# A change to a kernel

A Trainium2 kernel in raw Bass. Each change is traced through the code before it is run; then its result is given, and at the end why.

## The inputs

From the reference program:

~~~python
D_MODEL = 2048
BATCH = 1
SEQ = 256
DEPTH = 1
DEC_BATCH = 8
DEC_SEQ = 8
PAST_LEN = 2048
PAGE_SIZE = 128
SSM_WIDTH = 1024
SSM_GROUP_SIZE = 16
SSM_GROUPS = SSM_WIDTH // SSM_GROUP_SIZE
SSM_STATE = 64
DT_MIN = 0.001
DT_MAX = 0.1
HEAD_DIM = 128
HEADS_PER_GROUP = 4
WINDOWS = (128, 512, 2048)
DILATIONS = (1, 4, 16)
N_DIL_GROUPS = len(WINDOWS)
N_ATTN_HEADS = N_DIL_GROUPS * HEADS_PER_GROUP
QKV_WIDTH = N_ATTN_HEADS * HEAD_DIM
ATTN_OUT_WIDTH = HEADS_PER_GROUP * HEAD_DIM
ATTN_Q_BLOCK = 128
IN_SPLITS = (SSM_WIDTH, SSM_WIDTH + QKV_WIDTH, SSM_WIDTH + 2 * QKV_WIDTH,
             SSM_WIDTH + 3 * QKV_WIDTH, SSM_WIDTH + 3 * QKV_WIDTH + D_MODEL)
IN_WIDTH = SSM_WIDTH + 3 * QKV_WIDTH + 2 * D_MODEL
PEER_HEADS = 8
PEER_N_KEYS = 128
PEER_EXPERTS = PEER_N_KEYS ** 2
PEER_TOPK = 16
PEER_HALF_DIM = 128
PEER_QUERY_DIM = 2 * PEER_HALF_DIM
PEER_TOKEN_BLOCK = 128
DEEPNORM_ALPHA = (2.0 * DEPTH) ** 0.25
DEEPNORM_BETA = (8.0 * DEPTH) ** -0.25
LN_EPS = 1e-5
~~~

The reference program's inputs, by name, type and shape:

~~~text
x_prompt: float32 [1, 256, 2048]
x_sample: float32 [8, 8, 2048]
cache_kv_w128: float32 [8, 128, 2, 4, 128]
cache_kv_w512: float32 [8, 512, 2, 4, 128]
cache_kv_w2048: float32 [8, 2048, 2, 4, 128]
state_ssm: float32 [8, 64, 64, 2]
w_in: float32 [2048, 9728]
ssm_log_dt: float32 [64]
ssm_a_re: float32 [64, 64]
ssm_a_im: float32 [64, 64]
ssm_b_re: float32 [64, 64, 16]
ssm_b_im: float32 [64, 64, 16]
ssm_c_re: float32 [64, 16, 64]
ssm_c_im: float32 [64, 16, 64]
ssm_d: float32 [1024]
ssm_w_glu: float32 [1024, 1024]
w_branch_ssm: float32 [1024, 2048]
w_branch_attn: float32 [512, 2048]
w_out: float32 [2048, 2048]
ln1_g: float32 [2048]
ln1_b: float32 [2048]
peer_w_q: float32 [2048, 2048]
peer_sub_keys_1: float32 [128, 128]
peer_sub_keys_2: float32 [128, 128]
peer_u: float32 [16384, 2048]
peer_v: float32 [16384, 2048]
ln2_g: float32 [2048]
ln2_b: float32 [2048]
~~~

## The kernel

This version passes the check below. Parts that the changes do not touch are left out, as marked.

~~~python
from contextlib import ExitStack, contextmanager
import numpy as np
import concourse.bass as bass
from concourse import mybir
F32 = mybir.dt.float32
I32 = mybir.dt.int32
U32 = mybir.dt.uint32
ALU = mybir.AluOpType
ACT = mybir.ActivationFunctionType
AX = mybir.AxisListType
P = 128
D = 2048
KT = D // P
SEQ = 256
NB, NS = 8, 8
SAMPLE = NB * NS
T = SEQ + SAMPLE
PT = SEQ // P
HALF = D // 2
WS = 1024
QUADS = WS // P
# ... lines 22 to 24 left out
HD = 128
NG, NJ = 3, 4
WINDOWS, DILS = (128, 512, 2048), (1, 4, 16)
NHEAD = NG * NJ
QKV_TILES = 3 * NHEAD
CLASSES = (1, 4, NS)
CBLK = sum(CLASSES)
PAIRS = NJ // 2
# ... lines 33 to 40 left out
PH, PK, PTOP = 8, 128, 16
EXPERTS = PH * PTOP
# ... lines 43 to 54 stand in the diff
ROUND = 1.5 * 2.0 ** 23
TWO_PI_HI = 6.28125
TWO_PI_LO = 2.0 * float(np.pi) - TWO_PI_HI
PI_SAFE = 3.1415925
RING = 4
WSLOT = KT * P
# ... lines 61 to 70 left out
N_X = QUADS + QKV_TILES
# ... lines 72 to 75 left out
A_Q = A_OUT + KT
A_ALL = A_Q + KT
# ... lines 78 to 84 stand in the diff
QPARTS = KT // 2
A_DOTS = [4, 4, 4, 3, 3] + [3, 2] * 5 + [3] + [1] * 12 + [0] * 4
A_ADDS = [0, 0, 0, 2, 2] + [2, 3] * 5 + [2] + [1] * 16
U_TO = [A_PRE + sum(A_DOTS[:i + 1]) for i in range(SLOTS_B)]
# ... lines 89 to 95 stand in the diff
HEAD_EVAC = [max(N_SSM, N_SSM - O_FILL + PER_HEAD * (j + 1)) for j in range(NJ)]
assert HEAD_EVAC[PAIRS - 1] == N_SSM and HEAD_EVAC[-1] == N_X
SLOTS = 12
assert FILLS == SLOTS
# ... lines 100 to 102 left out
        self.eng, self.sem, self.done, self.base, self.i, self.per = eng, sem, 0, 0, None, 0
    def link(self, ins):
        self.done += 1
        ins.then_inc(self.sem, 1)
        if self.i is None:
            self.eng.wait_ge(self.sem, self.done)
        else:
            self.eng.wait_ge(self.sem, self.i * self.per + self.done)
# ... lines 111 to 118 left out
class Region:
    def __init__(self, arena, lo, hi):
        self.arena, self.at, self.hi = arena, lo, hi
    def take(self, *shape):
        n = int(np.prod(shape))
        lo = self.at
        self.at += n + n % 2
        assert self.at <= self.hi, (self.at, self.hi, shape)
        v = self.arena[:, lo:lo + n]
        if len(shape) > 1:
            c = "abcd"[:len(shape)]
            v = v.rearrange(f"p ({' '.join(c)}) -> p {' '.join(c)}", **dict(zip(c[1:], shape[1:])))
        return v
def spread(ap, dim, n):
    shape = list(ap.shape)
    return ap.unsqueeze(dim).to_broadcast(shape[:dim] + [n] + shape[dim:])
def layer_kernel(nc, A, O):
    with ExitStack() as ctx:
        COLS = 53200
        arena = ctx.enter_context(nc.sbuf_tensor("arena", [P, COLS], F32))
        ps = ctx.enter_context(nc.psum_tensor("ps", [P, 8, 512], F32))
        def sem(name):
            return ctx.enter_context(nc.semaphore(name))
        r = Region(arena, 0, COLS)
        xT = r.take(KT, T)
        ring = r.take(RING, WSLOT)
        ident = r.take(P)
        lo_qkv = r.at
        qkv = r.take(QKV_TILES, T)
        lo_g = r.at
# ... lines 149 to 152 left out
        hi_rot = r.at
# ... lines 154 to 160 left out
        lo_m = r.at
# ... lines 162 to 209 left out
        ptn = r.take(NG, SAMPLE)
        osamp = r.take(P)
        assert r.at <= lo_fin
        def at(lo, *shape):
# ... lines 214 to 229 stand in the diff
        lo_h = lo_acc + D
# ... lines 231 to 237 stand in the diff
        hT_a = r.take(KT, SAMPLE)
        q_a = r.take(HALF)
        qT_a = r.take(2 * PAIRED, P)
        x_a = r.take(HALF)
# ... lines 242 to 245 left out
        m_a = r.take(HALF)
        mT_a = r.take(KT, SAMPLE)
        g1_a, b1_a = r.take(HALF), r.take(HALF)
        mT = at(lo_m, KT, SEQ)
# ... lines 250 to 265 stand in the diff
        v16 = r.take(2, PTOP)
        i16 = r.take(2, PTOP)
        if16 = r.take(2, PTOP)
        t16 = r.take(PTOP)
        p16 = r.take(PTOP)
# ... lines 271 to 292 stand in the diff
        x_in = [sem(f"x_in_{c}") for c in range(4)]
        small_in = sem("ssm_small_in")
# ... lines 295 to 297 left out
        idx_ready = sem("expert_indices")
        b_in, c_in = sem("b_in"), sem("c_in")
        bb_ready, bt_done, bt_ready = sem("b_scaled"), sem("b_transposed"), sem("b_staged")
        cc_ready = sem("c_staged")
        bu_ready, bu_free = sem("bu_ready"), sem("bu_free")
        rotx_ready, magx_ready = sem("rotx_ready"), sem("magx_ready")
        h_ready, y_done, fin_done = sem("h_ready"), sem("y_done"), sem("final_copied")
        ypre_ready, g_ready = sem("ypre_ready"), sem("gelu_ready")
# ... lines 306 to 316 left out
        o_done, o_ready = sem("attended"), sem("attention_out")
        os_ready = sem("sample_attention_staged")
        sg_ready, merged = sem("gates_sigmoid"), sem("merged")
        ln_in = sem("ln1_in")
        resid, mean_done, cent, sq_ready, var_done = (
            sem("residual"), sem("mean"), sem("centred"), sem("squared"), sem("variance"))
        rv_ready, rs_ready, nrm, h_done = sem("rv"), sem("rsqrt"), sem("normed"), sem("h_feature")
        qh_ready, psc_done, sx_ready = sem("query_staged"), sem("subkey_scores"), sem("scores_out")
# ... lines 325 to 328 left out
        stat_in, stat_done = sem("half_statistics"), sem("statistics_joined")
        a_sq, a_rt = sem("sample_variance"), sem("sample_rsqrt")
# ... lines 331 to 344 stand in the diff
            eng.sem_inc(passed, 1)
        def slot(k):
            return ring[:, k, :].rearrange("p (k m) -> p k m", m=P)
        block = ctx.enter_context(nc.Block())
        @block.sync
        def _(sp):
            def load(k, src, cols=WSLOT):
                sp.dma_start(ring[:, k, 0:cols], src).then_inc(wsem[k], 16)
# ... lines 353 to 402 left out
            def stream(lo, hi):
                assert (hi - lo) % RING == 0 and lo % RING == 0
                with sp.Fori(0, (hi - lo) // RING) as i:
                    for k in range(RING):
                        sp.wait_ge(used, i * RING + (lo - RING + k + 1))
                        load(k, A["w"][i * RING + (lo + k)])
            stream(N_GLU + RING, N_GLU + A_BS)
            sp.wait_ge(o_ready, 3 * PAIRS)
            for dst, name in ((x_a, "x_halves"), (g1_a, "g1_halves"), (b1_a, "b1_halves")):
                sp.dma_start(dst, A[name]).then_inc(a_in, 16)
            sp.wait_ge(stored, (NJ + 1) * 16)
# ... lines 414 to 420 stand in the diff
                for c in range(2):
                    sp.dma_start(htok_a[hh * SAMPLE:(hh + 1) * SAMPLE, c * HALF:(c + 1) * HALF],
                                 h_a[c * SAMPLE:(c + 1) * SAMPLE, :]).then_inc(packed, 16)
            stream(N_GLU + A_Q + RING, N_B)
            for n in range(N_B, N_MERGE):
                sp.wait_ge(used, n - RING + 1)
# ... lines 427 to 430 left out
            stream(N_MERGE, N_OUT + RING)
# ... lines 432 to 451 stand in the diff
                    ins = pe.matmul(out, lhs(k), rhs(k), start=(k == 0), stop=(k == n - 1))
                return ins
            for n in range(N_PRE):
                pe.wait_ge(wsem[n % RING], 16 * (n // RING + 1))
# ... lines 456 to 463 left out
            def tile(kind, x, parts=(0, 1)):
                m = SSM_AT[kind, x]
                n = N_PRE + m
                if 0 in parts:
                    pe.wait_ge(wsem[n % RING], 16 * (n // RING + 1))
                    pe.wait_ge(evac, n - 1)
                s = slot(n % RING)
                for t in range(min(parts) * KT // 2, (max(parts) + 1) * KT // 2):
                    ins = pe.matmul(ps[:, n % 2, 0:T], s[:, t, :], xT[:, t, :], start=(t == 0), stop=(t == KT - 1))
                if 1 in parts:
                    ins.then_inc(used, 1)
# ... lines 475 to 480 left out
            def b_u(q, j):
# ... lines 482 to 484 left out
                for part in range(2):
                    for i in (j, j + 1):
                        lo = 32 * i
# ... lines 488 to 491 left out
            def c_h(q, j):
# ... lines 493 to 495 left out
                for part in range(2):
                    for i in (j, j + 1):
                        lo = 32 * i
# ... lines 499 to 505 left out
            for q in range(QUADS):
                last = q + 1 == QUADS
                tile("head", 2 * q)
# ... lines 509 to 515 left out
                    tile("head", 2 * q + 1, (0,))
                    b_u(q + 1, 0)
                    tile("head", 2 * q + 1, (1,))
# ... lines 519 to 644 left out
            def halves(bank, lhs, chunk, first):
                for b in range(2):
                    for c in range(2):
                        ins = pe.matmul(ps[c * SAMPLE:(c + 1) * SAMPLE, bank + b, :], lhs,
                                        chunk[:, c * HALF + b * 512:c * HALF + (b + 1) * 512],
                                        start=first, stop=True, skip_group_check=True)
                return ins
# ... lines 652 to 752 left out
            def merge_tile(i, k):
                p = 4 * (k % 2)
                def at(t):
                    n = 3 * k + t
                    pe.wait_ge(wsem[n % RING], i * (3 * 16) + 16 * (N_B // RING + n // RING + 1))
                    return slot(n % RING)
# ... lines 759 to 771 left out
            def add_to_mean(t):
                pe.wait_ge(resid, t + RING + 1)
                return pe.matmul(ps[:, 4, 0:SEQ], onesm, xT[:, t, 0:SEQ], start=(t == 0), stop=(t == KT - 1),
                                 skip_group_check=True)
            pe.wait_ge(ln_in, 2 * 16)
            for t in range(KT):
# ... lines 778 to 780 left out
                matmuls(ps[:, k, 0:SEQ], lambda u: slot(k)[:, u, :], lambda u: mT[:, u, :], KT).then_inc(used, 1)
# ... lines 782 to 786 left out
            for t in range(KT):
                if t % 4 == 0:
# ... lines 789 to 804 stand in the diff
                pe.wait_ge(sx_ready, i * RING + (k + 1))
                for a in range(PT):
                    ins = pe.matmul(ps[:, 2 + p, a * PK:(a + 1) * PK], qh[:, p, a * P:(a + 1) * P],
                                    k12[:, p, :], start=(a == 0), stop=(a == PT - 1), skip_group_check=True)
                ins.then_inc(psc_done, 1)
            with pe.Fori(0, KT // RING) as i:
                for k in range(RING):
                    pe.wait_ge(wsem[k], i * 16 + (16 * (N_OUT // RING) + 16))
                    pe.wait_ge(qh_ready, i * RING + (k + 1))
                    matmuls(ps[:, k % 2, 0:SEQ], lambda t: slot(k)[:, t, :], lambda t: xT[:, t, 0:SEQ],
                            KT).then_inc(used, 1)
# ... lines 816 to 859 stand in the diff
                act.sem_inc(s, n)
            act.wait_ge(small_in, 7 * 16)
            act.activation(s_dt, s_dt, ACT.Exp).then_inc(su_dt, 1)
            act.wait_ge(su_arg, 1)
            act.activation(mag, s_u, ACT.Exp).then_inc(su_act, 1)
# ... lines 865 to 1021 left out
            for i in range(KT):
                act.wait_ge(used, N_B + 3 * i + 2)
                act.wait_ge(merged, i + 1)
                b0 = 4 * (i % 2)
# ... lines 1026 to 1035 left out
            for c in range(4):
                act.wait_ge(cent, c + 1)
                act.activation(sq[:, 4 * c:4 * c + 4, :], xT[:, 4 * c:4 * c + 4, 0:SEQ], ACT.Square).then_inc(sq_ready, 1)
            act.wait_ge(rv_ready, 1)
            act.activation(rs, rv, ACT.Sqrt).then_inc(rs_ready, 1)
            for t in range(KT):
# ... lines 1042 to 1052 stand in the diff
                    act.wait_ge(used, i * RING + (N_OUT + k + 1))
                    act.wait_ge(psc_done, i * RING + (k + 1))
                    act.activation(qh[:, p, :], ps[:, p, 0:SEQ], ACT.Copy).then_inc(qh_ready, 1)
                    act.wait_ge(psc_done, i * RING + (k + 3))
# ... lines 1057 to 1080 stand in the diff
            chain = Chain(pool, poc)
            pool.wait_ge(su_rot, 1)
            def rotation(i, j):
                pool.wait_ge(h_ready, i * PER_QUAD + (j + 1))
# ... lines 1085 to 1138 left out
            def sample_rows(table, e, buf, sem_):
                off = bass.IndirectOffsetOnAxis(eidx_a[:, e:e + 1].bitcast(I32), 0)
# ... lines 1141 to 1145 left out
                sample_rows("peer_u", e, ub[e % URING], usem[e % URING])
            def sample_v(e):
                if e == 0:
                    pool.wait_ge(a_sx, 2)
                if e >= VA:
                    pool.wait_ge(va_used, e - VA + 1)
                sample_rows("peer_v", e, vb[e % VA], vsem[e % VA])
# ... lines 1153 to 1155 left out
            for i in range(SLOTS_B):
                for e in range(U_FROM[i], U_TO[i]):
# ... lines 1158 to 1200 stand in the diff
            TT, TS, STT = dve.tensor_tensor, dve.tensor_scalar, dve.scalar_tensor_tensor
            dve.wait_ge(su_dt, 1)
# ... lines 1203 to 1355 left out
            def refined_root():
                link(TT(lnr[:, 3:4], lnr[:, 2:3], lnr[:, 1:2], ALU.mult))
                link(TT(lnr[:, 3:4], lnr[:, 3:4], lnr[:, 1:2], ALU.mult))
                link(TS(lnr[:, 3:4], lnr[:, 3:4], -0.5, 1.5, ALU.mult, ALU.add))
                link(TT(lnr[:, 1:2], lnr[:, 1:2], lnr[:, 3:4], ALU.mult))
# ... lines 1361 to 1367 left out
            def half_norm(n, f, g, b, bank, out):
                dve.wait_ge(stat_done, n)
                link(dve.tensor_copy(bna, ps[:, bank, 0:2]))
                link(TT(lnr[:, 2:3], bna[:, 0:1], bna[:, 0:1], ALU.mult))
                link(TT(lnr[:, 2:3], bna[:, 1:2], lnr[:, 2:3], ALU.subtract))
                link(TS(lnr[:, 2:3], lnr[:, 2:3], EPS, None, ALU.add))
                dve.reciprocal(lnr[:, 0:1], lnr[:, 2:3]).then_inc(a_sq, 1)
                STT(halved(out), f, bna[:, 0:1], halved(g), ALU.subtract, ALU.mult)
                dve.wait_ge(a_rt, n)
# ... lines 1377 to 1382 stand in the diff
                ins = TT(joined[:, c * SAMPLE:(c + 1) * SAMPLE], ident[:, 0:SAMPLE], ident[:, SAMPLE:P], ALU.add)
            link(ins)
            link(TS(joined, joined, 0.5, None, ALU.mult))
            dve.wait_ge(a_sig, 2)
            dve.wait_ge(used, N_GLU + A_OUT)
# ... lines 1388 to 1391 left out
            dve.wait_ge(used, N_GLU + A_Q)
# ... lines 1393 to 1399 stand in the diff
                    for s in range(2):
                        ins = dve.max(v16[:, s, lo:lo + 8], sc2[:, s, :])
# ... lines 1402 to 1422 left out
                TS(ab[:, 0, :].bitcast(U32), p16.bitcast(U32), 4, None, ALU.logical_shift_right)
                link(TS(ab[:, 1, :].bitcast(U32), p16.bitcast(U32), PTOP - 1, None, ALU.bitwise_and))
                link(dve.tensor_copy(abf, ab.bitcast(U32)))
# ... lines 1426 to 1451 stand in the diff
                    dve.wait_ge(packed, 4 * 16)
                dve.wait_ge(usem[k], 16 * (e // URING + 1))
                dve.tensor_tensor_reduce(ub[k], ub[k], htok_a, 1.0, 0.0, ALU.mult, ALU.add,
                                         act_a[:, e:e + 1]).then_inc(ua_used, 1)
            def sample_add(e):
                if e % PTOP == 0:
                    one = slice(e, e + PTOP)
                    dve.wait_ge(a_gelu, e // PTOP + 1)
                    link(TT(wgt_a[:, one], gel_a[:, one], gate_a[:, one], ALU.mult))
                k = e % VA
                dve.wait_ge(vsem[k], 16 * (e // VA + 1))
                if e:
                    dve.wait_ge(va_used, e)
                    STT(acc_a, vb[k], wgt_a[:, e:e + 1], acc_a, ALU.mult, ALU.add).then_inc(va_used, 1)
                else:
                    TS(acc_a, vb[k], wgt_a[:, 0:1], None, ALU.mult).then_inc(va_used, 1)
            def sample_steps(i):
                if i < PAIRED - 2:
                    sample_topk(i + 2)
# ... lines 1471 to 1477 stand in the diff
                    sample_add(e)
            dve.wait_ge(peer_in, 2 * 16)
# ... lines 1480 to 1500 left out
            dve.reciprocal(rv, var).then_inc(rv_ready, 1)
            dve.wait_ge(rs_ready, 1)
            link(TT(nt, var, rs, ALU.mult))
            link(TT(nt, nt, rs, ALU.mult))
            link(TS(nt, nt, -0.5, 1.5, ALU.mult, ALU.add))
            link(TT(rs, rs, nt, ALU.mult))
# ... lines 1507 to 1592 stand in the diff
    return np.ascontiguousarray(w.reshape(k, P, N // n, n).transpose(2, 1, 0, 3))
def constants():
    f = np.float32
# ... lines 1596 to 1599 left out
    for g, (w, d) in enumerate(zip(WINDOWS, DILS)):
        off = (P + np.arange(P))[:, None] - np.arange(SEQ)[None, :]
        ok = (off >= 0) & (off <= w) & (off % d == 0)
        dist[:, g] = np.where(ok, off, FAR)
        for b in range(NB):
            for i in range(NS):
                row = i % CLASSES[g] + d * np.arange(P)
                off = w + i - row
# ... lines 1608 to 1611 left out
    mask = np.ones((P, T))
    mask[:, SEQ::NS] = 0
# ... lines 1614 to 1620 stand in the diff
        "dist_n": np.tile(dist_n, (2, 1, 1)).astype(f),
    }
def lay_out(x):
# ... lines 1624 to 1627 left out
    u, heads, gs, ga = w[:QUADS], w[QUADS:QUADS + QKV_TILES], w[N_X:N_X + KT], w[N_X + KT:]
# ... lines 1629 to 1638 left out
    lo = WS + 3 * NHEAD * HD
# ... lines 1640 to 1650 left out
    def blocks(re, im):
        both = np.stack([re, im], axis=2).reshape(QUADS, PER_QUAD, 2, 64, 2, 16)
# ... lines 1653 to 1663 left out
    both = np.stack([np.concatenate(ks, axis=3), np.concatenate(vs, axis=3)])
    both = both.reshape(2, PAIRS, 2, 2, CSTEPS, P, CBLK, P).transpose(1, 0, 4, 5, 2, 3, 6, 7)
# ... lines 1666 to 1670 left out
    out["x_halves"] = half_rows(x["x_sample"].reshape(SAMPLE, D))
    for to, name in (("g1", "ln1_g"), ("b1", "ln1_b"), ("g2", "ln2_g"), ("b2", "ln2_b")):
        out[f"{to}_halves"] = half_rows(np.tile(x[name], (SAMPLE, 1)))
# ... lines 1674 to 1679 stand in the diff
    import concourse.bacc as bacc
    from concourse.bass_utils import run_bass_kernel_spmd
    arrays = lay_out({k: np.asarray(v) for k, v in inputs.items()})
    nc = bacc.Bacc("TRN2", target_bir_lowering=False, num_devices=1)
    A = {k: nc.dram_tensor(f"in_{k}", v.shape, F32, kind="ExternalInput").ap() for k, v in arrays.items()}
    O = {k: nc.dram_tensor(f"out_{k}", s, F32, kind="ExternalOutput").ap() for k, s in OUTS.items()}
# ... lines 1686 to 1693 left out
~~~

## The check

Each version is built for the chip and then run in the instruction-level simulator with its race detector on. The run must end, and the outputs must be finite and agree with the reference within bounds. A version can fail by a data race, a semaphore race, a deadlock, NaN or inf, wrong values, a read of memory that it has not written, or a refusal by the build. The simulator fills memory that was never written with NaN and refuses most reads of bytes that still belong to an earlier tile.

## Change 1, to the kernel above

~~~diff
--- before.py
+++ after.py
@@ -43,12 +43,15 @@
 HEADS = PT * PH
 PAIRED = PH // 2
 EA = PAIRED * PTOP
-LAG = 2
-AHEAD = 24
-ROWS = HEADS * PTOP
-DIAGS = 4
-URING, VRING = 4, 8
+URING = 4
 VA = 4
+SLABS = PK
+EARLY = 80
+GROUP = 4
+GROUPS = SEQ // GROUP
+GRING = 4
+SBANKS = 4
+VPAIRS = PK // 2
 ALPHA = 2.0 ** 0.25
 EPS = 1e-5
 NEG = -3.0e38
@@ -78,7 +81,10 @@
 N_B = N_GLU + A_ALL
 N_MERGE = N_B + 3 * KT
 N_OUT = N_MERGE + KT
-N_ALL = N_OUT + KT
+N_U = N_OUT + KT
+N_V = N_U + SLABS
+N_ALL = N_V + 2 * VPAIRS
+assert N_U % RING == 0 and N_V % RING == 0
 assert N_GLU % RING == 0 and A_ALL % RING == 0
 SLOTS_B = 2 * KT
 A_PRE = 6
@@ -89,7 +95,9 @@
 V_TO = [sum(A_ADDS[:i + 1]) for i in range(SLOTS_B)]
 U_FROM, V_FROM = [A_PRE] + U_TO[:-1], [0] + V_TO[:-1]
 assert U_TO[-1] == EA and V_TO[-1] <= EA
-LATE = 9
+S_FINAL, S_STAT = 6, 12
+GATES_T = (30, 54)
+Y_SAMPLE = 60
 HEAD_DOTTED = [next(i for i in range(SLOTS_B) if U_TO[i] >= (h + 1) * PTOP) for h in range(PAIRED)]
 assert all(V_TO[i] <= PTOP * sum(d < i for d in HEAD_DOTTED) for i in range(SLOTS_B))
 FILLS = N_X - N_SSM
@@ -214,16 +222,13 @@
             return Region(arena, lo, COLS).take(*shape)
         segs = [lo_qkv + (PER_HEAD * j + 1) * T for j in range(NJ)]
         ub = [at(lo, D) for lo in segs]
-        diag = at(segs[0] + D, DIAGS, P)
         qh = at(segs[1] + D, 2, SEQ)
         r = Region(arena, segs[2] + D, segs[2] + 8 * T)
         k12 = r.take(2, PK)
-        adiag = r.take(P)
         joined = r.take(P)
         r = Region(arena, segs[3] + D, segs[3] + 8 * T)
         pairs = r.take(SAMPLE)
         onesm = r.take(P)
-        iota = r.take(PTOP)
         ln1 = r.take(2, KT)
         lo_v = lo_a
         lo_acc = lo_v + (VA - 1) * D
@@ -231,7 +236,7 @@
         lo_m = lo_h + D
         lo_gg = lo_m + 2 * D
         assert lo_gg + D == hi_rot
-        vb = [at(lo_g, D)] + [at(lo_v + k * D, D) for k in range(VA - 1)] + [at(k * D, D) for k in range(VRING - VA)]
+        vb = [at(lo_g, D)] + [at(lo_v + k * D, D) for k in range(VA - 1)]
         acc_a, htok_a = at(lo_acc, D), at(lo_h, D)
         r = Region(arena, lo_v, lo_acc)
         y_a, h_a = r.take(HALF), r.take(HALF)
@@ -250,16 +255,12 @@
         sq = mT
         r = Region(arena, lo_m, lo_gg)
         g2_a, b2_a, yt_a = r.take(HALF), r.take(HALF), r.take(HALF)
-        yt = at(lo_m, D)
-        g2, b2 = at(lo_acc, D), at(lo_h, D)
         r = Region(arena, lo_gg, hi_rot)
         gsg = r.take(2, 2, SEQ)
         gp = r.take(2, 2, SEQ)
-        htok = [at(hi_rot, D), at(lo_gg, D)]
         lo_sx = hi_rot + QUADS * T
         sx = at(lo_sx, PT, 2 * PH, PK)
         sx_a = at(lo_sx, 2 * PAIRED, PK)
-        quarter = at(lo_sx, 512)
         r = Region(arena, lo_sx + HALF, lo_sx + D)
         var, rv, rs, nt = (r.take(SEQ) for _ in range(4))
         r = Region(arena, lo_sx + PT * 2 * PH * PK, COLS)
@@ -271,22 +272,31 @@
         ab = r.take(2, PTOP)
         abf = r.take(2, PTOP)
         e12 = r.take(2, PTOP)
-        gsum = r.take(PAIRED)
-        gsum_b, ginv = r.take(HEADS), r.take(1)
+        gsum = r.take(PH)
         oh = r.take(2, PTOP, PTOP)
         cand = r.take(PTOP, PTOP)
         sc2 = r.take(2, PK)
-        eidx = r.take(PT, EXPERTS)
-        gate = r.take(PT, EXPERTS)
-        idxs = r.take(2, 2, 8)
-        act_ = r.take(2 * PTOP)
-        gel = r.take(HEADS, PTOP)
-        wgt = r.take(PTOP)
+        picks = r.take(PT, 3, EXPERTS)
         eidx_a, gate_a, act_a, gel_a, wgt_a = (r.take(EA) for _ in range(5))
         bns = r.take(4, 6)
         bna = r.take(2)
         bnx = r.take(2)
         lnr = r.take(4)
+        numbers = r.take(PK)
+        iota = numbers[:, 0:PTOP]
+        adiag = r.take(P)
+        wt = at(lo_qkv, SLABS, SEQ)
+        assert lo_qkv + SLABS * SEQ <= lo_sx
+        r = Region(arena, lo_sx, lo_sx + PT * 2 * PH * PK)
+        picksT = r.take(3, SEQ)
+        hot1 = r.take(GRING, GROUP, EARLY)
+        hot2 = r.take(GRING, GROUP, PK)
+        r = Region(arena, lo_sx, lo_sx + PT * 2 * PH * PK)
+        bns_p = r.take(PT, 4, 6)
+        bna_p = r.take(PT, 2)
+        lnr_p = r.take(4, PT)
+        g2, b2 = at(0, D), at(D, D)
+        yt = [at(lo_qkv + a * D, D) for a in range(PT)]
         wsem = [sem(f"weights_{k}") for k in range(RING)]
         used = sem("tile_multiplied")
         evac = sem("tile_evacuated")
@@ -331,14 +341,14 @@
         a_idx, a_gelu, a_summed = sem("sample_indices"), sem("sample_gelu"), sem("sample_summed")
         ua_used, va_used, a_f, l2a_in, ya_ready = (
             sem("sample_u_used"), sem("sample_v_used"), sem("sample_f"), sem("sample_ln2_in"), sem("sample_y"))
-        ht_done, ht_ready = sem("h_transposed"), sem("h_token_major")
         peer_in = sem("peer_small_in")
         gd_ready, ge_ready = sem("gate_diff"), sem("gate_exp")
+        picked, picks_done, picks_ready = sem("picks_normed"), sem("picks_transposed"), sem("picks_staged")
+        slab_done = sem("slab_gelu")
+        hot_ready, gate_done, gated = sem("one_hots"), sem("gates_spread"), sem("slabs_gated")
+        residual_in = sem("residual_turned")
         usem = [sem(f"u_rows_{k}") for k in range(URING)]
-        vsem = [sem(f"v_rows_{k}") for k in range(VRING)]
-        u_used, v_used2 = sem("u_rows_used"), sem("v_rows_used")
-        gelu_ready, dg_ready = sem("expert_gelu"), sem("diagonals")
-        quarter_used, quarter_done = sem("quarter_rows_used"), sem("quarter_added")
+        vsem = [sem(f"v_rows_{k}") for k in range(VA)]
         l2_in, l2_sq, y_ready, y_out = sem("ln2_in"), sem("ln2_sqrt"), sem("y_ready"), sem("y_out")
         passed = sem("waits_passed")
         def hold(eng):
@@ -414,7 +424,7 @@
             sp.dma_start(ln1, A["ln1"]).then_inc(ln_in, 16)
             sp.dma_start(onesm, A["ones"]).then_inc(ln_in, 16)
             sp.dma_start(k12, A["sub_keys"]).then_inc(peer_in, 16)
-            sp.dma_start(iota, A["iota"]).then_inc(peer_in, 16)
+            sp.dma_start(numbers, A["numbers"]).then_inc(peer_in, 16)
             stream(N_GLU + A_BS, N_GLU + A_Q + RING)
             sp.wait_ge(a_h, 1)
             for hh in range(2):
@@ -432,20 +442,32 @@
             sp.wait_ge(h_done, KT)
             sp.dma_start(g2_a, A["g2_halves"]).then_inc(l2a_in, 16)
             sp.dma_start(b2_a, A["b2_halves"]).then_inc(l2a_in, 16)
-            stream(N_OUT + RING, N_ALL)
+            stream(N_OUT + RING, N_U)
+            def slabs(lo, hi):
+                with sp.Fori(0, (hi - lo) // RING) as i:
+                    for k in range(RING):
+                        sp.wait_ge(used, i * RING + (N_U + lo - RING + k + 1))
+                        load(k, A["peer_ut"][i * RING + (lo + k)])
+            slabs(0, Y_SAMPLE)
             sp.wait_ge(ya_ready, 1)
             for c in range(2):
                 sp.dma_start(O["y"][SEQ:T, c * HALF:(c + 1) * HALF],
                              yt_a[c * SAMPLE:(c + 1) * SAMPLE, :]).then_inc(y_out, 16)
+            slabs(Y_SAMPLE, SLABS)
+            with sp.Fori(0, 2 * VPAIRS // RING) as i:
+                for k in range(RING):
+                    sp.wait_ge(used, i * RING + (N_V - RING + k + 1))
+                    load(k, A["peer_vt"][i * RING + k])
+            sp.wait_ge(residual_in, 2)
             sp.dma_start(g2, A["ln2"][0]).then_inc(l2_in, 16)
             sp.dma_start(b2, A["ln2"][1]).then_inc(l2_in, 16)
             for a in range(PT):
                 sp.wait_ge(y_ready, a + 1)
-                sp.dma_start(O["y"][a * P:(a + 1) * P, :], yt).then_inc(y_out, 16)
+                sp.dma_start(O["y"][a * P:(a + 1) * P, :], yt[a]).then_inc(y_out, 16)
             sp.wait_ge(y_out, (2 + PT) * 16)
         @block.tensor
         def _(pe):
-            for s, n in ((y_done, 2), (psc_done, 2), (v_used2, VRING), (bt_done, 1), (bu_ready, 1)):
+            for s, n in ((y_done, 2), (psc_done, 2), (bt_done, 1), (bu_ready, 1)):
                 pe.sem_inc(s, n)
             def matmuls(out, lhs, rhs, n, skip=False):
                 for k in range(n):
@@ -789,16 +811,7 @@
                     pe.wait_ge(sq_ready, t // 4 + 1)
                 ins = pe.matmul(ps[:, 5, 0:SEQ], onesm, sq[:, t, :], start=(t == 0), stop=(t == KT - 1))
             ins.then_inc(var_done, 1)
-            for q in range(4):
-                pe.wait_ge(h_done, 4 * (q + 1))
-                for a in range(PT):
-                    n = PT * q + a
-                    if n >= 4:
-                        pe.wait_ge(ht_ready, n - 3)
-                    for t in range(4):
-                        ins = pe.transpose(ps[:, 4 + n % 4, t * P:(t + 1) * P],
-                                           xT[:, 4 * q + t, a * P:(a + 1) * P], ident)
-                    ins.then_inc(ht_done, 1)
+            pe.wait_ge(h_done, KT)
             def subkey_scores(i, k):
                 p = k % 2
                 pe.wait_ge(qh_ready, i * RING + (k + 3))
@@ -816,44 +829,75 @@
                     if k:
                         subkey_scores(i, k - 1)
                 subkey_scores(i, RING - 1)
-            pe.wait_ge(ht_ready, 4 * PT)
-            pe.wait_ge(a_summed, 1)
-            halves(4, adiag[0:SAMPLE, 0:SAMPLE], htok_a[0:SAMPLE, :], True)
-            halves(4, pairs, acc_a, False).then_inc(a_f, 1)
-            for a in range(PT):
-                b0 = 4 * a
-                if a == 0:
+            def sample_summed():
+                pe.wait_ge(a_summed, 1)
+                halves(4, adiag[0:SAMPLE, 0:SAMPLE], htok_a[0:SAMPLE, :], True)
+                halves(4, pairs, acc_a, False).then_inc(a_f, 1)
+            def sample_joined():
+                pe.wait_ge(stat_in, 2)
+                pe.matmul(ps[:, 6, 0:2], joined, bnx, start=True, stop=True).then_inc(stat_done, 1)
+            def picks_turned(a):
+                pe.wait_ge(picked, a + 1)
+                for v in range(3):
+                    ins = pe.transpose(ps[:, 7, v * P:(v + 1) * P], picks[:, a, v, :], ident)
+                ins.then_inc(picks_done, 1)
+            def spread_gates(x):
+                n = EARLY if x < GROUPS else SLABS - EARLY
+                pe.wait_ge(hot_ready, x + 1)
+                if x >= SBANKS:
+                    pe.wait_ge(gated, x - SBANKS + 1)
+                for j in range(GROUP):
+                    ins = pe.matmul(ps[:, 4 + x % SBANKS, j * n:(j + 1) * n], hot2[:, x % GRING, j, :],
+                                    hot1[:, x % GRING, j, 0:n], start=(j == 0), stop=(j == GROUP - 1),
+                                    skip_group_check=True)
+                ins.then_inc(gate_done, 1)
+            for c in range(SLABS):
+                k = c % RING
+                pe.wait_ge(wsem[k], 16 * ((N_U + c) // RING + 1))
+                if c == 0:
+                    pe.wait_ge(qh_ready, KT + 2)
+                if c == 2:
                     pe.wait_ge(sx_ready, KT + 2)
-                else:
-                    pe.wait_ge(ya_ready, 1)
-                for q in range(4):
-                    pe.matmul(ps[:, b0 + q, :], adiag, htok[a][:, q * 512:(q + 1) * 512],
-                              start=True, stop=False, skip_group_check=True)
-                def head(h, first, blocks):
-                    for e in range(PTOP):
-                        n = first + e
-                        v = e % VRING
-                        pe.wait_ge(vsem[v], h * (16 * PTOP // VRING) + (16 * (n // VRING + 1) + (16 * EA // VA if v < VA else 0)))
-                        pe.wait_ge(dg_ready, h * PTOP + (n + 2))
-                        hold(pe)
-                        for q in range(blocks):
-                            ins = pe.matmul(ps[:, b0 + q, :], diag[:, e % DIAGS, :], vb[v][:, q * 512:(q + 1) * 512],
-                                            start=False, stop=True, skip_group_check=True)
-                        ins.then_inc(v_used2, 1)
-                if a == 0:
-                    with pe.Fori(0, PH - 1) as h:
-                        head(h, 0, 4)
-                    pe.wait_ge(stat_in, 2)
-                    pe.matmul(ps[:, 6, 0:2], joined, bnx, start=True, stop=True).then_inc(stat_done, 1)
-                    head(0, (PH - 1) * PTOP, 4)
-                else:
-                    with pe.Fori(0, PH - LAG) as h:
-                        head(h, EXPERTS, 4)
-                    with pe.Fori(0, LAG) as h:
-                        head(h, EXPERTS + (PH - LAG) * PTOP, 3)
-                    pe.wait_ge(quarter_used, VRING + LAG * PTOP)
-                    pe.matmul(ps[:, b0 + 3, :], ident, quarter, start=False, stop=True,
-                              skip_group_check=True).then_inc(quarter_done, 1)
+                if c >= SBANKS:
+                    pe.wait_ge(slab_done, c - SBANKS + 1)
+                matmuls(ps[:, c % SBANKS, 0:SEQ], lambda t: slot(k)[:, t, :], lambda t: xT[:, t, 0:SEQ],
+                        KT).then_inc(used, 1)
+                if c == S_FINAL:
+                    sample_summed()
+                if c == S_STAT:
+                    sample_joined()
+                if c in GATES_T:
+                    picks_turned(GATES_T.index(c))
+                if c >= EARLY:
+                    for x in range(2 * (c - EARLY), min(2 * (c - EARLY) + 2, GROUPS)):
+                        spread_gates(x)
+            for s in range(2):
+                for a in range(PT):
+                    for q in range(2):
+                        b = 4 * s + 2 * a + q
+                        if s == 0:
+                            pe.wait_ge(slab_done, SLABS - SBANKS + b + 1)
+                        for t in range(4):
+                            kt = 8 * s + 4 * q + t
+                            ins = pe.matmul(ps[:, b, t * P:(t + 1) * P], xT[:, kt, a * P:(a + 1) * P], adiag,
+                                            start=(t == 0), stop=False, skip_group_check=True)
+                ins.then_inc(residual_in, 1)
+                for m in range(VPAIRS):
+                    n = N_V + s * VPAIRS + m
+                    k = n % RING
+                    pe.wait_ge(wsem[k], 16 * (n // RING + 1))
+                    if s == 0:
+                        pe.wait_ge(gated, GROUPS if 2 * m < EARLY else 2 * GROUPS)
+                    for cc in range(2):
+                        for a in range(PT):
+                            for q in range(2):
+                                ins = pe.matmul(ps[:, 4 * s + 2 * a + q, :], wt[:, 2 * m + cc, a * P:(a + 1) * P],
+                                                ring[:, k, cc * HALF + q * 512:cc * HALF + (q + 1) * 512],
+                                                start=False, stop=True, skip_group_check=True)
+                    ins.then_inc(used, 1)
+                    if s == 0:
+                        for x in range(GROUPS + 2 * m, min(GROUPS + 2 * m + 2, 2 * GROUPS)):
+                            spread_gates(x)
         @block.scalar
         def _(act):
             for s, n in ((qh_ready, 2), (sx_ready, 2), (bt_ready, 1), (g_ready, 1)):
@@ -1042,11 +1086,6 @@
                 act.wait_ge(nrm, t // 4 + 1)
                 act.activation(xT[:, t, 0:SEQ], xT[:, t, 0:SEQ], ACT.Identity, bias=ln1[:, 1, t:t + 1],
                                scale=ln1[:, 0, t:t + 1]).then_inc(h_done, 1)
-            for q in range(4):
-                for a in range(PT):
-                    n = PT * q + a
-                    act.wait_ge(ht_done, n + 1)
-                    act.activation(htok[a][:, q * 512:(q + 1) * 512], ps[:, 4 + n % 4, :], ACT.Copy).then_inc(ht_ready, 1)
             with act.Fori(0, KT // RING) as i:
                 for k in range(RING):
                     p = k % 2
@@ -1057,24 +1096,27 @@
                     hold(act)
                     act.activation(sx[:, :, i * RING + k, :],
                                    ps[:, 2 + p, 0:PT * PK].rearrange("p (a k) -> p a k", a=PT), ACT.Copy).then_inc(sx_ready, 1)
-            gates_of = gate.rearrange("p a (h k) -> p (a h) k", k=PTOP)
-            def head_gelu(h):
-                one = gates_of[:, h, :]
-                act.wait_ge(idx_ready, h + 1)
-                act.activation(one, one, ACT.Exp, accum_out=gsum_b[:, h:h + 1]).then_inc(ge_ready, 1)
-                act.wait_ge(u_used, (h + 1) * PTOP + URING)
-                lo = h % 2 * PTOP
-                act.activation(gel[:, h, :], act_[:, lo:lo + PTOP], ACT.Gelu_apprx_tanh).then_inc(gelu_ready, 1)
-            def norm_sqrt(a):
-                act.wait_ge(l2_sq, a + 1)
-                act.activation(lnr[:, 1:2], lnr[:, 0:1], ACT.Sqrt).then_inc(rs_ready, 1)
-            for h in range(HEADS):
-                head_gelu(h)
-                if h == PH - 1:
+            def picks_exp(a):
+                act.wait_ge(idx_ready, PH * (a + 1))
+                act.activation(picks[:, a, 2, :], picks[:, a, 2, :], ACT.Exp).then_inc(ge_ready, 1)
+            def stage_picks(a):
+                act.wait_ge(picks_done, a + 1)
+                act.activation(picksT[:, :, a * P:(a + 1) * P], ps[:, 7, 0:3 * P].rearrange("p (v t) -> p v t", v=3),
+                               ACT.Copy).then_inc(picks_ready, 1)
+            for c in range(SLABS):
+                act.wait_ge(used, N_U + c + 1)
+                if c == Y_SAMPLE:
+                    act.wait_ge(y_out, 2 * 16)
+                act.activation(wt[:, c, :], ps[:, c % SBANKS, 0:SEQ], ACT.Gelu_apprx_tanh).then_inc(slab_done, 1)
+                if c == S_STAT:
                     sample_root(2)
-                if h == PH:
-                    norm_sqrt(0)
-            norm_sqrt(1)
+                for a in range(PT):
+                    if c == GATES_T[a] - 6:
+                        picks_exp(a)
+                    if c == GATES_T[a]:
+                        stage_picks(a)
+            act.wait_ge(l2_sq, 1)
+            act.activation(lnr_p[:, 1, :], lnr_p[:, 0, :], ACT.Sqrt).then_inc(rs_ready, 1)
         @block.gpsimd
         def _(pool):
             pool.sem_inc(fin_done, 2)
@@ -1158,43 +1200,11 @@
                     sample_u(e)
                 for e in range(V_FROM[i], V_TO[i]):
                     sample_v(e)
-            columns = eidx.rearrange("p a e -> p (a e)")
-            def prompt_rows(table, n, buf, sem_):
-                off = bass.IndirectOffsetOnAxis(columns[:, n:n + 1].bitcast(I32), 0)
-                pool.indirect_dma_start(buf, None, A[table], off).then_inc(sem_, 16)
-            def u_row(n):
-                if n % PTOP == 0:
-                    pool.wait_ge(idx_ready, n // PTOP + 1)
-                pool.wait_ge(u_used, n + 1)
-                prompt_rows("peer_u", n, ub[n % URING], usem[n % URING])
-            def v_row(n):
-                pool.wait_ge(v_used2, n + 1)
-                last = n - (HEADS - LAG) * PTOP
-                if last >= VRING:
-                    pool.wait_ge(quarter_used, last + 1)
-                prompt_rows("peer_v", n, vb[n % VRING], vsem[n % VRING])
-            late = EA - LATE
-            for e in range(V_TO[-1], late + VA):
+            for e in range(V_TO[-1], EA):
                 sample_v(e)
-            pool.wait_ge(ua_used, EA)
-            for n in range(URING):
-                u_row(n)
-            for e in range(late + VA, EA):
-                sample_v(e)
-                u_row(URING + e - late - VA)
-            for n in range(URING + EA - late - VA, AHEAD):
-                u_row(n)
-            pool.wait_ge(va_used, EA)
-            pool.wait_ge(used, N_ALL)
-            pool.wait_ge(ht_done, 4 * PT)
-            for n in range(ROWS):
-                if n + AHEAD < ROWS:
-                    u_row(n + AHEAD)
-                v_row(n)
         @block.vector
         def _(dve):
-            for s, n in ((bu_free, 2), (h_ready, 2), (merged, 2), (resid, RING), (u_used, URING),
-                         (ypre_ready, 1), (dg_ready, 1)):
+            for s, n in ((bu_free, 2), (h_ready, 2), (merged, 2), (resid, RING), (ypre_ready, 1)):
                 dve.sem_inc(s, n)
             chain = Chain(dve, dvc)
             link = chain.link
@@ -1377,6 +1387,7 @@
                 refined_root()
                 return STT(out, out, lnr[:, 1:2], b, ALU.mult, ALU.add)
             dve.wait_ge(stored, (NJ + 1) * 16)
+            dve.wait_ge(o_ready, 3 * PAIRS)
             TT(pairs, ident[:, 0:SAMPLE], ident[:, SAMPLE:P], ALU.add)
             TS(adiag, ident, ALPHA, None, ALU.mult)
             for c in range(2):
@@ -1393,7 +1404,7 @@
             link(STT(halved(y_a), halved(x_a), ALPHA, ps[:, 2:4, :], ALU.mult, ALU.add))
             half_stats(halved(y_a))
             half_norm(1, halved(y_a), g1_a, b1_a, 4, h_a).then_inc(a_h, 1)
-            def topk_head(scores_, gate_, eidx_, ready):
+            def topk_head(scores_, gate_, pick):
                 link(dve.tensor_copy(sc2, scores_))
                 hold(dve)
                 for lo in (0, 8):
@@ -1426,26 +1437,25 @@
                 io = spread(spread(iota, 1, PTOP), 1, 2)
                 link(TT(oh, spread(abf, 3, PTOP), io, ALU.is_equal))
                 link(TT(oh, oh, spread(if16, 2, PTOP), ALU.mult))
-                link(dve.tensor_reduce(e12, oh, AX.X, ALU.add))
-                STT(eidx_.bitcast(I32), e12[:, 0, :], float(PK), e12[:, 1, :], ALU.mult, ALU.add).then_inc(ready, 1)
-            TOPK_LINKS = 14
+                return dve.tensor_reduce(pick, oh, AX.X, ALU.add)
             def gates(gate_, heads, n):
                 dve.wait_ge(ge_ready, n)
                 gv = gate_.rearrange("p (h k) -> p h k", h=heads)
                 gs = gsum[:, 0:heads]
                 link(dve.tensor_reduce(gs, gv, AX.X, ALU.add))
                 link(dve.reciprocal(gs, gs))
-                link(TT(gv, gv, spread(gs, 2, PTOP), ALU.mult))
-            heads_of = sx.rearrange("p a s k -> p (a s) k")
-            gflat = gate.rearrange("p a e -> p (a e)")
-            eflat = eidx.rearrange("p a e -> p (a e)")
+                return TT(gv, gv, spread(gs, 2, PTOP), ALU.mult)
             def tile_topk(h):
-                topk_head(heads_of[:, bass.ds(h * 2, 2), :], gflat[:, bass.ds(h * PTOP, PTOP)],
-                          eflat[:, bass.ds(h * PTOP, PTOP)], idx_ready)
+                a, one = h // PH, slice(h % PH * PTOP, (h % PH + 1) * PTOP)
+                dve.wait_ge(sx_ready, 2 * (h % PH) + 4)
+                topk_head(sx[:, a, 2 * (h % PH):2 * (h % PH) + 2, :], picks[:, a, 2, one],
+                          picks[:, a, 0:2, one]).then_inc(idx_ready, 1)
             def sample_topk(h):
                 dve.wait_ge(a_sx, h // 2 + 1)
                 one = slice(h * PTOP, (h + 1) * PTOP)
-                topk_head(sx_a[:, 2 * h:2 * h + 2, :], gate_a[:, one], eidx_a[:, one], a_idx)
+                link(topk_head(sx_a[:, 2 * h:2 * h + 2, :], gate_a[:, one], e12))
+                STT(eidx_a[:, one].bitcast(I32), e12[:, 0, :], float(PK), e12[:, 1, :], ALU.mult,
+                    ALU.add).then_inc(a_idx, 1)
             def sample_dot(e):
                 k = e % URING
                 if e == 0:
@@ -1471,7 +1481,7 @@
                 if i == PAIRED - 3:
                     dve.sem_inc(gd_ready, 1)
                 if i == PAIRED - 2:
-                    gates(gate_a, PAIRED, 1)
+                    link(gates(gate_a, PAIRED, 1))
                 for e in range(U_FROM[i], U_TO[i]):
                     sample_dot(e)
                 for e in range(V_FROM[i], V_TO[i]):
@@ -1507,86 +1517,82 @@
             for c in range(4):
                 part = xT[:, 4 * c:4 * c + 4, 0:SEQ]
                 TT(part, part, spread(rs, 1, 4), ALU.mult).then_inc(nrm, 1)
-            def dot(n):
-                k = n % URING
-                if n % PTOP == 0 and n >= 2 * PTOP:
-                    dve.wait_ge(gelu_ready, n // PTOP - 1)
-                dve.wait_ge(usem[k], 16 * ((EA + n) // URING + 1))
-                place = n % (2 * PTOP)
-                dve.tensor_tensor_reduce(ub[k], ub[k], htok[n // EXPERTS], 1.0, 0.0, ALU.mult,
-                                         ALU.add, act_[:, place:place + 1]).then_inc(u_used, 1)
-            def weights(h):
-                dve.wait_ge(ge_ready, h + 2)
-                link(dve.reciprocal(ginv, gsum_b[:, h:h + 1]))
-                dve.wait_ge(gelu_ready, h + 1)
-                dve.wait_ge(dg_ready, h * PTOP + 1)
-                link(STT(wgt, gel[:, h, :], ginv, gflat[:, h * PTOP:(h + 1) * PTOP], ALU.mult, ALU.mult))
-            def diagonal(n):
-                dve.wait_ge(v_used2, n + 1 + VRING - DIAGS)
-                e = n % PTOP
-                TS(diag[:, n % DIAGS, :], ident, wgt[:, e:e + 1], None, ALU.mult).then_inc(dg_ready, 1)
-            def add_quarter(n):
-                v, e = n % VRING, n % PTOP
-                dve.wait_ge(vsem[v], 16 * (n // VRING + 1) + (16 * EA // VA if v < VA else 0))
-                dve.wait_ge(quarter_used, n - (HEADS - LAG) * PTOP + VRING)
-                STT(quarter, vb[v][:, 3 * 512:], wgt[:, e:e + 1], quarter, ALU.mult, ALU.add).then_inc(quarter_used, 1)
-            for e in range(V_TO[-1], EA - LATE):
+            for e in range(V_TO[-1], EA):
                 sample_add(e)
-            dve.wait_ge(sx_ready, 4)
-            tile_topk(0)
-            for n in range(LATE):
-                sample_add(EA - LATE + n)
-                dot(n)
             dve.wait_ge(va_used, EA)
             dve.sem_inc(a_summed, 1)
-            dve.wait_ge(sx_ready, 6)
-            tile_topk(1)
-            for n in range(LATE, AHEAD):
-                dot(n)
-            dve.wait_ge(sx_ready, KT + 2)
-            def second_norm(a):
-                f = ps[:, 4 * a:4 * a + 4, :]
-                dve.wait_ge(v_used2, VRING + EXPERTS * (a + 1))
-                for q in range(4):
-                    ins = dve.bn_stats(bns[:, q, :], f[:, q, :])
-                link(ins)
-                link(dve.bn_aggr(bna, bns.rearrange("p a b -> p (a b)")))
-                link(TS(lnr[:, 2:3], bna[:, 1:2], EPS, None, ALU.add))
-                dve.reciprocal(lnr[:, 0:1], lnr[:, 2:3]).then_inc(l2_sq, 1)
-                dve.wait_ge(l2_in, 2 * 16)
-                dve.wait_ge(y_out, 16 * (2 + a))
-                y4, g4 = (v.rearrange("p (q n) -> p q n", q=4) for v in (yt, g2))
-                STT(y4, f, bna[:, 0:1], g4, ALU.subtract, ALU.mult)
-                dve.wait_ge(rs_ready, a + 2)
-                refined_root()
-                STT(yt, yt, lnr[:, 1:2], b2, ALU.mult, ALU.add).then_inc(y_ready, 1)
             sample_f = ps[:, 4:6, :]
-            for h in range(HEADS):
-                if h == PH - 1:
+            for h in range(PH):
+                tile_topk(h)
+                if h == 1:
                     dve.wait_ge(a_f, 1)
                     half_stats(sample_f)
-                if h == HEADS - LAG:
-                    dve.wait_ge(idx_ready, HEADS)
-                    dve.memset(quarter, 0.0).then_inc(quarter_used, VRING)
-                if h > HEADS - LAG:
-                    dve.wait_ge(quarter_used, (h - (HEADS - LAG)) * PTOP + VRING)
-                weights(h)
-                for e in range(PTOP):
-                    n = h * PTOP + e
-                    if e == 1 and h + 2 < HEADS:
-                        tile_topk(h + 2)
-                    if n + AHEAD < ROWS:
-                        dot(n + AHEAD)
-                    diagonal(n)
-                    if h >= HEADS - LAG:
-                        add_quarter(n)
-                    if h == PH - 1 and e == 4:
-                        dve.wait_ge(l2a_in, 2 * 16)
-                        half_norm(2, sample_f, g2_a, b2_a, 6, yt_a).then_inc(ya_ready, 1)
-                    if h == PH and e == 4:
-                        second_norm(0)
-            dve.wait_ge(quarter_done, 1)
-            second_norm(1)
+                if h == 4:
+                    dve.wait_ge(l2a_in, 2 * 16)
+                    half_norm(2, sample_f, g2_a, b2_a, 6, yt_a).then_inc(ya_ready, 1)
+            tile_topk(PH)
+            gates(picks[:, 0, 2, :], PH, 2).then_inc(picked, 1)
+            for h in range(PH + 1, HEADS):
+                tile_topk(h)
+            gates(picks[:, 1, 2, :], PH, 3).then_inc(picked, 1)
+            def one_hots(x):
+                lo, hi = (0, EARLY) if x < GROUPS else (EARLY, SLABS)
+                t = x % GROUPS * GROUP
+                if x >= GRING:
+                    dve.wait_ge(gate_done, x - GRING + 1)
+                first = picksT[:, 0, t:t + GROUP]
+                TT(hot1[:, x % GRING, :, 0:hi - lo], spread(numbers[:, lo:hi], 1, GROUP), spread(first, 2, hi - lo),
+                   ALU.is_equal)
+                for j in range(GROUP):
+                    ins = TS(hot2[:, x % GRING, j, :], numbers, picksT[:, 1, t + j:t + j + 1],
+                             picksT[:, 2, t + j:t + j + 1], ALU.is_equal, ALU.mult)
+                ins.then_inc(hot_ready, 1)
+            def gate_slabs(x):
+                lo, hi = (0, EARLY) if x < GROUPS else (EARLY, SLABS)
+                t = x % GROUPS * GROUP
+                dve.wait_ge(gate_done, x + 1)
+                dve.wait_ge(slab_done, hi)
+                w_ = wt[:, lo:hi, t:t + GROUP]
+                g_ = ps[:, 4 + x % SBANKS, 0:GROUP * (hi - lo)].rearrange("p (j c) -> p c j", j=GROUP)
+                TT(w_, w_, g_, ALU.mult).then_inc(gated, 1)
+            dve.wait_ge(picks_ready, PT)
+            for x in range(2 * GROUPS):
+                one_hots(x)
+                if x >= 2:
+                    gate_slabs(x - 2)
+            for x in range(2 * GROUPS - 2, 2 * GROUPS):
+                gate_slabs(x)
+            def block_stats(s):
+                for a in range(PT):
+                    for q in range(2):
+                        ins = dve.bn_stats(bns_p[:, a, 2 * s + q, :], ps[:, 4 * s + 2 * a + q, :])
+                return ins
+            dve.wait_ge(used, N_V + VPAIRS)
+            block_stats(0)
+            dve.wait_ge(used, N_ALL)
+            link(block_stats(1))
+            for a in range(PT):
+                ins = dve.bn_aggr(bna_p[:, a, :], bns_p[:, a].rearrange("p a b -> p (a b)"))
+            link(ins)
+            link(TS(lnr_p[:, 2, :], bna_p[:, :, 1], EPS, None, ALU.add))
+            dve.reciprocal(lnr_p[:, 0, :], lnr_p[:, 2, :]).then_inc(l2_sq, 1)
+            dve.wait_ge(l2_in, 2 * 16)
+            def centred(a):
+                for s in range(2):
+                    f = ps[:, 4 * s + 2 * a:4 * s + 2 * a + 2, :]
+                    y2, g_ = (v[:, s * HALF:(s + 1) * HALF].rearrange("p (q n) -> p q n", q=2) for v in (yt[a], g2))
+                    ins = STT(y2, f, bna_p[:, a, 0:1], g_, ALU.subtract, ALU.mult)
+                return ins
+            centred(0)
+            dve.wait_ge(rs_ready, 2)
+            link(TT(lnr_p[:, 3, :], lnr_p[:, 2, :], lnr_p[:, 1, :], ALU.mult))
+            link(TT(lnr_p[:, 3, :], lnr_p[:, 3, :], lnr_p[:, 1, :], ALU.mult))
+            link(TS(lnr_p[:, 3, :], lnr_p[:, 3, :], -0.5, 1.5, ALU.mult, ALU.add))
+            link(TT(lnr_p[:, 1, :], lnr_p[:, 1, :], lnr_p[:, 3, :], ALU.mult))
+            for a in range(PT):
+                if a:
+                    link(centred(a))
+                STT(yt[a], yt[a], lnr_p[:, 1, a:a + 1], b2, ALU.mult, ALU.add).then_inc(y_ready, 1)
 def tiles_of(w, k, n):
     K, N = w.shape
     assert K == k * P
@@ -1614,7 +1620,7 @@
     mask[:, 0] = 0
     return {
         "ident": np.eye(P, dtype=f), "ones": np.full((P, P), 1.0 / D, f), "mask": mask.astype(f),
-        "iota": np.tile(np.arange(PTOP, dtype=f), (P, 1)),
+        "numbers": np.tile(np.arange(PK, dtype=f), (P, 1)),
         "slopes": np.tile(slopes.reshape(NG, NJ).T.astype(f)[None], (P, 1, 1)),
         "slopes_s": np.repeat(slopes.reshape(NG, PAIRS, 2).transpose(2, 1, 0), SAMPLE, axis=0).astype(f),
         "dist": dist.astype(f), "dist_c": np.tile(dist_c, (2, 1, 1)).astype(f),
@@ -1674,6 +1680,8 @@
     out["ln2"] = np.stack([np.tile(x["ln2_g"], (P, 1)), np.tile(x["ln2_b"], (P, 1))])
     out["sub_keys"] = np.stack([x["peer_sub_keys_1"].T, x["peer_sub_keys_2"].T], axis=1)
     out["peer_u"], out["peer_v"] = x["peer_u"], x["peer_v"]
+    out["peer_ut"] = x["peer_u"].reshape(SLABS, PK, KT, P).transpose(0, 3, 2, 1).reshape(SLABS, P, WSLOT)
+    out["peer_vt"] = x["peer_v"].reshape(VPAIRS, 2, PK, 2, HALF).transpose(3, 0, 2, 1, 4).reshape(2 * VPAIRS, PK, 2 * HALF)
     return {k: np.ascontiguousarray(v) for k, v in out.items()}
 OUTS = {"y": (T, D), "kv": (P, 2 * NHEAD, T), "ssm": (P, STILES, 2, NFIN)}
 def kernel(**inputs):
~~~

### Trace

1. Hunks in order.
 - Constants: LAG, AHEAD, VRING and others go; SLABS=128, EARLY=80, GROUP=4, GROUPS=64, GRING=SBANKS=4, VPAIRS=64 come.
 - N_U, N_V and N_ALL extend the ring's tile count by 128+128.
 - S_FINAL=6, S_STAT=12 and Y_SAMPLE=60 place the sample work, GATES_T=(30,54) the turning of picks.
 - Buffers: diag, quarter, htok, eidx and gate go; picks, numbers, adiag (moved), wt, picksT, hot1/hot2, bns_p/bna_p/lnr_p, and moved g2/b2/yt come.
 - Semaphores: picked, picks_done, picks_ready, slab_done, hot_ready, gate_done, gated, residual_in.
 - SP streams peer_ut and peer_vt. PE runs slabs, gate spreading and V. ACT does gelu, exp and staging. Pool loses the prompt gathers. DVE does top-k, one-hots, gating and the last norm.
 - Host: numbers, peer_ut, peer_vt.

2. Space. xT 5120 + ring 8192 + ident 128 puts lo_qkv at 13440 columns. qkv takes 36*320=11520, so lo_g is +11520. lo_v=lo_a and `assert lo_gg + D == hi_rot` give hi_rot=lo_a+8*2048; lo_sx adds 2560. The width X from lo_g to lo_a is in omitted lines. The wt assert needs 30464+X >= 32768, so X >= 2304.
 The tail is 128 (v16..p16) + 96 + 8 + 512 + 256 + 256 + 768 + 320 + 32 + 128 + 128 = 2632. The end is 13440+30464+X+4096+2632 <= 53200, so X <= 2568. A QUADS*T block (2560) would satisfy both with 8 columns left, or 32 bytes per partition. X is not printed, so the total cannot be closed in bytes; nothing printed exceeds it. hot2's region is exact: 768+1280+2048=4096.

3. wt over live sample buffers? Slab c writes columns lo_qkv+256c. ub[0] starts at +320 (c=1); its dots precede DVE's nrm increments, and h_done follows nrm, with PE waiting `h_done, KT`. qh lies at 5248..5760 (c=20..22); PE passed `sx_ready, KT + 2` at c=2. joined lies at 8384 (c=32,33); it is read at c=12, before `used` reaches that slab. pairs and onesm (c=43) are read at c=6 or sooner. vb[0] at 11520 is c=45; PE waits a_summed at c=6, after va_used reaches 64. For X=2560, vb[1] starts at c=55, acc_a at 79 and htok_a at 87, all after the c=6 matmuls. g2_a, b2_a and yt_a begin near c=95; ACT waits `y_out, 2 * 16` at c=60, so their readers and the store have ended. Every overlap has a wait in front.

4. Can c=60 hang? SP issues slabs 0..59 before `ya_ready`. DVE sets that at h=4, needing sx, a_f (PE c=6), stat_done (PE c=12) and a_rt. ACT's sample_root(2) at c=12 waits for DVE's second a_sq at h=4, which needs PE c=12; PE there needs of ACT only slab_done 9. The second stat_in comes at h=1 after a_f. No cycle. picks_exp(0) at c=24 needs idx_ready 8; picked 1 then frees PE c=30. The second round at 48 and 54 runs alike.

5. Ring. Slab 0 onward: wait used N_U+lo-4+k+1+4i, i.e. the previous tenant of slot k multiplied. 60 and 68 divide by 4. PE waits 16*((N_U+c)//4+1), with N_U%4==0. V loads use N_V-4+k+1+4i, one load in flight per slot, so wsem counts are unambiguous.

6. PSUM slab banks. c=0 bank 0 waits qh_ready 18 (2 initial +16), c=2 sx_ready 18; c=4 waits slab_done 1; c=127 waits 124. Bank 7 at c=54: is ACT's stage_picks(0) read finished? slab_done 51 is raised by later ACT work, and the queue is strict FIFO; `picked` 2 also follows picks_exp(1). Spread x=0..3 have no gated wait, but hot_ready follows DVE's sample reads of banks 4..6 and `picks_ready, PT`. x=4 waits gated 1, x=127 waits 124.

7. picksT over sx? picksT covers columns 0..767 of lo_sx; sx for a=0 is 0..2047, a=1 is 2048..4095. stage_picks(0) follows picked 1, after heads 0..7 were copied to sc2, so a=1 is not touched. hot1 and hot2 are written by DVE only after all top-k. One-hot x waits gate_done x-3, so ring slot x%4 is free.

8. Gate loop liveness. DVE order is one_hots(0),(1),(2),gate(0),(3),gate(1)... PE x=0,1 at c=80, x=62,63 at c=111. gate(0) needs slab_done 80, already supplied. PE's m=0 waits gated 64: gate(63) comes after one_hots(65), which needs gate_done 62, and gate(63) needs 64; both are met by c=111. Then x=64,65 follow m=0; one_hots(66) needs 63, gate(64) needs 65. Last x=126,127 at m=31; m=40 waits gated 128. No stall. m=39 reads slabs 78,79, inside EARLY; later DVE writes touch 80..127 only.

9. Values. peer_ut [slab,d,kt,key] matches lhsT; out is [key,token]. hot2ᵀ·hot1 gives [second key, first key], and `"p (j c) -> p c j"` lines it up with wt[:, lo:hi, t:t+4]. Repeated experts sum. 4*80=320 columns fit a bank. peer_vt index s*64+m, columns cc*1024+q*512, matches the rhs slice. Residual: xT tile kt=8s+4q+t times ALPHA·ident lands at t*128 of bank 4s+2a+q; start only at t=0 clears bits, later tiles overwrite clear columns, and V then accumulates, as the Trainium skill's PSUM page states.

10. Bank handover. s=0 waits slab_done 125..128 per bank; s=1 writes banks 4..7 after gated 128. DVE stats on 0..3 wait N_V+64, on 4..7 N_ALL. One PSUM input per DVE instruction holds, as the PSUM page requires.

11. Late buffers. g2/b2 overwrite xT columns 0..4095; residual_in 2 comes after the last residual matmul, and PE matmuls complete in order. yt overwrites slabs 0..15 after used N_ALL. bns_p sits over spent picksT. rs_ready 2, l2_sq 1 and y_out 64 agree with their increments. centred(0) is followed by waited links before its re-read; centred(1) is linked.

12. Moved adiag and numbers lie in the tail once used by earlier phases. SP and DVE both stand behind `stored` and `o_ready, 3 * PAIRS`; the attention readers are omitted, so the printed waits decide. numbers is awaited through `peer_in, 2 * 16`. The two pointer scalars of the one-hot TS are both fp32, so they have the same dtype, as the Trainium skill's VectorE page demands.

13. Removed waits (ht_ready, v_used2, u_used, quarter) go with their buffers; no printed reader remains. sx_ready 2h+4 is right for score pair 2h,2h+1.

14. Weighing: no fault found. The riskiest access is wt written over the sample's buffers, closed by a_summed at c=6 and `act.wait_ge(y_out, 2 * 16)` at c=60. Remaining doubt lies in the tight tail and the unseen attention buffers. The forecast is a pass.

Verdict before the run: it passes the check (chance of passing: 80 in 100).

### Result

The version passed the check. It also gave the right result on a Trainium2 chip.

## Why change 1 passed

A near version failed with a data race:

~~~text
PsumBankConflict: PSUM bank conflict (core 0): PE WRITE(ps) and the earlier Activation READ(ps) both use PSUM bank 3, partitions 0-31, and nothing orders them: the earlier instruction is Activation instruction #253 and engine PE is only synchronized with Activation instructions through #252.
Prior Instruction I-9001 : ACT Activation out=[dt.float32@arena_set:R[Activation_tmp_8999][[53200, 128], [2048, 2], [1, 128]]] in=[dt.float32@ps_set+1536:[[4096, 128], [1, 256]], 0, 1, 0] func=ActivationFunctionType.Copy  update:S[scores_out]++1
[cut]
~~~

From that version to this one:

~~~diff
--- before.py
+++ after.py
@@ -855,4 +855,8 @@
                 k = c % RING
                 pe.wait_ge(wsem[k], 16 * ((N_U + c) // RING + 1))
+                if c == 0:
+                    pe.wait_ge(qh_ready, KT + 2)
+                if c == 2:
+                    pe.wait_ge(sx_ready, KT + 2)
                 if c >= SBANKS:
                     pe.wait_ge(slab_done, c - SBANKS + 1)
~~~

The easiest break is the handover of PSUM banks 0 to 3 from the query and score phase to the first four slabs. The slab loop waits on `slab_done` only from `c >= SBANKS`, so slabs 0 to 3 have no slab wait in front.

ACT evacuates scores from `ps[:, 2 + p, ...]`, and the last one (k=3, p=1) reads bank 3. It raises `sx_ready` to 2+16=18. Slab 3 writes bank 3, so `if c == 2: pe.wait_ge(sx_ready, KT + 2)` is what puts that read before it.

The near version lacks both added waits. Its message names an ACT Copy at `ps_set+1536` (1536/512 = bank 3) that updates `scores_out`, and a PE write to bank 3, likely slab 3's matmul. PE was ordered only through #252, likely the last `qh` copy: the last `subkey_scores` already waits `qh_ready` 3*4+3+3=18. So the added `qh_ready` wait repeats a guarantee, and the `sx_ready` one is decisive. Slab 2's bank was already safe, since ACT's queue is strict FIFO and the bank 2 score copy precedes that `qh` copy.

The rule is in the message and in the Trainium skill's PSUM page: two engines must not use one bank and quadrant unordered.

The trace in hindsight. The forecast was right. Step 6 decided it: "c=2 sx_ready 18" is the line that the near version lacked, with the right count. Steps 2, 3 and 12 rested on left-out lines: the width X, the value of PER_HEAD behind the segment columns, and the earlier users of the tail. The pass settles for the simulator that the build has room and that no race was met there. Step 14 named the `wt` writes as the riskiest access; the near run shows that the bank handover of step 6 was at least as exposed.

To carry over. When a new PE loop reuses PSUM banks from an earlier phase and its own ring wait starts only after the first trips, check each early trip's bank for a wait on the last evacuation of that bank, not on an earlier one by the same engine.
